# A change to a kernel

A Trainium2 kernel in Tile for eight cores. Each change is traced through the code before it is run; then its result is given, and at the end why.

## The inputs

From the reference program:

~~~python
D_MODEL = 1024
BATCH = 1
SEQ = 256
DEPTH = 2
DEC_BATCH = 1
DEC_SEQ = 1024
PAST_LEN = 128
N_MIXERS = 2
N_ATTN_LAYERS = (DEPTH + 1) // 2
N_CONV_LAYERS = DEPTH // 2
HEAD_DIM = 64
N_HEADS = D_MODEL // HEAD_DIM
N_KV_HEADS = 4
GROUP = N_HEADS // N_KV_HEADS
Q_DIM = N_HEADS * HEAD_DIM
KV_DIM = N_KV_HEADS * HEAD_DIM
QKV_DIM = Q_DIM + 2 * KV_DIM
Q_BLOCK = 128
GRID_W = 64
ROPE_AXIS_DIM = HEAD_DIM // 2
ROPE_THETA = 10000.0
CONV_WIDTH = 31
CONV_PAD = CONV_WIDTH // 2
FFN_DIM = ((8 * D_MODEL + 3 * 256 - 1) // (3 * 256)) * 256
RMS_EPS = 1e-6
LN_EPS = 1e-5
kernel_name = "hybrid_axial_gqa_conformer_encoder"
_first_inputs = setup_float32
_narrow_inputs = setup_float32
~~~

## The kernel

This version passes the check below.

~~~python
from contextlib import ExitStack
import ml_dtypes
import numpy as np
import concourse.bass as bass
import concourse.tile as tile
from concourse import mybir
BF = mybir.dt.bfloat16
F32 = mybir.dt.float32
F16 = mybir.dt.float16
F32R = mybir.dt.float32r
A = mybir.AluOpType
AF = mybir.ActivationFunctionType
AX = mybir.AxisListType
ALL = ("core_a", "core_b", "hbm")
NS, NP, T = 128, 32, 160
FF = 2816
NF = FF // 128
WS = 160
NI, NE = 98, 62
WP = 64
W = WS + WP
RING = 26
def input_shard_spec():
    return {"x_prompt": (None, ALL, None), "x_sample": (None, ALL, None)}
def _rope_table():
    inv = (np.float32(10000.0) ** (-np.arange(0, 32, 2, dtype=np.float32) / np.float32(32))).astype(np.float32)
    out = np.zeros((8, 128, 2, T), np.float32)
    d = np.arange(128) % 64
    for r in range(8):
        loc = np.concatenate([np.arange(15, 113), np.arange(15), np.arange(113, 128)])
        tok = np.concatenate([128 * r + loc, 32 * r + np.arange(NP)])
        row = (tok // 64).astype(np.float32)
        col = (tok % 64).astype(np.float32)
        for p in range(128):
            a = (row if d[p] < 32 else col) * inv[d[p] % 16]
            out[r, p, 0] = np.cos(a)
            out[r, p, 1] = np.sin(a)
    return out
def _consts():
    c = np.zeros((128, 5, 128), np.float32)
    c[:, 0, :] = np.eye(128)
    c[:, 1, :] = 1.0
    for b in range(2):
        c[64 * b : 64 * b + 64, 2, 64 * b : 64 * b + 64] = 1.0
    for m in range(128):
        if m % 32 < 16:
            c[m + 16, 3, m] = -1.0
        else:
            c[m - 16, 3, m] = 1.0
    for s in range(4):
        for k in range(8):
            if 4 * k + s < 31:
                c[4 * k + s, 4, s * 8 + k] = 1.0
        c[32 * s : 32 * s + 32, 4, 64:96] = np.eye(32)
    return c
def bc(ap, n, axis=1):
    v = ap.unsqueeze(axis)
    shp = list(v.shape)
    shp[axis] = n
    return v.broadcast_to(shp)
def kernel(tc, ins, outs):
    nc = tc.nc
    PE, DVE, ACT, POOL = nc.tensor, nc.vector, nc.scalar, nc.gpsimd
    wq_d = ins["w_qkv"][0]
    grp = [list(range(8))]
    rope_d = nc.inline_tensor(_rope_table().reshape(8, 128, 2 * T), name="rope_tab")
    const_d = nc.inline_tensor(_consts().reshape(128, 640).astype(ml_dtypes.bfloat16), name="const_tab")
    with ExitStack() as es:
        P = es.enter_context(tc.sbuf_pool(name="persist", bufs=1))
        WT = es.enter_context(tc.sbuf_pool(name="wts", bufs=1))
        PS = es.enter_context(tc.psum_pool(name="psum", bufs=8))
        at = ExitStack()
        AP_ = at.enter_context(tc.sbuf_pool(name="attn", bufs=1))
        AW = at.enter_context(tc.sbuf_pool(name="attnw", bufs=2))
        def bank():
            return PS.tile([128, 512], F32, name="bk", tag="bk", bufs=8)
        def wblk(src, c0, k0=0, nk=8, gate=None):
            t = WT.tile([128, 8, 256], BF, name="wb", tag="wb", bufs=RING)
            if gate is not None:
                DVE.tensor_copy(t[0:1, 0, 0:1], gate)
            for a, b in ((0, nk // 2), (nk // 2, nk)):
                nc.sync.dma_start(
                    out=t[:, a:b, :],
                    in_=src[128 * (k0 + a) : 128 * (k0 + b), c0 : c0 + 256].rearrange("(k p) c -> p k c", p=128),
                )
            return t
        warm = AP_.tile([128, 512], BF, name="warm")
        DVE.memset(warm[:], 0.0)
        ACT.preload_act_table_set("natural_log_exp_and_others")
        wb_ = bank()
        for _ in range(10):
            PE.matmul(wb_[:], warm[:, 0:128], warm[:], start=True, stop=True)
        xs = AP_.tile([128, 1024], BF, name="xs")
        xp = AP_.tile([32, 1024], BF, name="xp")
        cst = P.tile([128, 640], BF, name="cst")
        vrA = AP_.tile([16, 128], BF, name="vrA")
        vrB = AP_.tile([96, 128], BF, name="vrB")
        DVE.memset(vrA[:], 0.0)
        DVE.memset(vrB[:], 0.0)
        nc.sync.dma_start(out=xs[0:98, :], in_=ins["x_sample"][0, 15:113, :])
        nc.scalar.dma_start(out=cst[:], in_=const_d[:, :])
        nc.sync.dma_start(out=xs[98:113, :], in_=ins["x_sample"][0, 0:15, :])
        nc.scalar.dma_start(out=xp[:], in_=ins["x_prompt"][0])
        nc.sync.dma_start(out=xs[113:128, :], in_=ins["x_sample"][0, 113:128, :])
        nc.sync.dma_start(out=vrA[0:8, :], in_=ins["attn_norm_g"][0].rearrange("(n c) -> n c", c=128))
        for i, nm in enumerate(("q_norm_g", "k_norm_g")):
            nc.scalar.dma_start(
                out=vrA[8 + i : 9 + i, :].rearrange("p (h c) -> p h c", h=2), in_=bc(ins[nm][0:1, :], 2)
            )
        wk_ = wblk(wq_d, 1024)
        wv_ = wblk(wq_d, 1280)
        wq = [wblk(wq_d, 256 * i) for i in range(4)]
        pid_p = nc.gpsimd.partition_id()
        rope = AP_.tile([128, 2, T], F32, name="rope")
        POOL.dma_start(out=rope[:], in_=rope_d[bass.ds(pid_p, 1), :, :].rearrange("r p (a t) -> (r p) a t", a=2))
        VR = {"ag": 0, "q_norm_g": 8, "k_norm_g": 9}
        dwr = AP_.tile([32, 1024], BF, name="dwr")
        def late_loads():
            r0 = 0
            for nm, ap in (
                ("fg0", ins["ffn_norm_g"][0]),
                ("fg1", ins["ffn_norm_g"][1]),
                ("cg", ins["conv_norm_g"][0]),
                ("bin", ins["conv_b_in"][0]),
                ("dwb", ins["dw_b"][0]),
                ("lng", ins["conv_ln_g"][0]),
                ("lnb", ins["conv_ln_b"][0]),
                ("bo", ins["conv_b_out"][0]),
                ("fin", ins["final_norm_g"]),
            ):
                n = ap.shape[0] // 128
                POOL.dma_start(out=vrB[r0 : r0 + n, :], in_=ap.rearrange("(n c) -> n c", c=128))
                VR[nm] = 16 + r0
                r0 += n
            POOL.dma_start(out=dwr[0:31, :], in_=ins["dw_w"][0])
        ident = cst[:, 0:128]
        ones = cst[:, 128:256]
        blk1 = cst[:, 256:384]
        rotT = cst[:, 384:512]
        sel = cst[:, 512:544]
        rep32 = cst[:, 576:608]
        def ffn_weights(li):
            g, u = [], []
            for i in range(11):
                g.append(wblk(ins["w_gate"][li], 256 * i))
                u.append(wblk(ins["w_up"][li], 256 * i))
            d = [[wblk(ins["w_down"][li], 256 * i, k0, min(8, NF - k0)) for k0 in (0, 8, 16)] for i in range(4)]
            return g, u, d
        eps6 = P.tile([128, 2], F32, name="eps6")
        DVE.memset(eps6[:, 0:1], 1e-6)
        DVE.memset(eps6[:, 1:2], 1e-5)
        rs = AP_.tile([128, 2], F32, name="rs")
        DVE.memset(rs[:], 1.0)
        VA = AP_.tile([128, 8, 4, 65], BF, name="VA")
        VAp = AP_.tile([128, 2, 4, 65], BF, name="VAp")
        vl = AP_.tile([128, 2, 4, 65], BF, name="vl")
        DVE.memset(vl[:, :, :, 64:65], 1.0)
        x = P.tile([128, 8, T], F32, name="x")
        xg = P.tile([128, 8, T], BF, name="xg")
        sq = P.tile([128, 8, T], BF, name="sq")
        xn = AP_.tile([128, 8, T], F16, name="xn")
        junk = AP_.tile([128, 1024], BF, name="junk")
        junk2 = AP_.tile([32, 1024], BF, name="junk2")
        vec = P.tile([128, 112], F32, name="vec")
        vt = bank()
        ACT.activation(junk[:], xs[:], AF.Square, accum_out=rs[:, 0:1])
        DVE.scalar_tensor_tensor(junk2[:], xp[:], 1.0, xp[:], A.mult, A.mult, accum_out=rs[0:32, 1:2])
        def V(nm, i=0, n=1):
            return vec[:, VR[nm] + i : VR[nm] + i + n]
        tvs = []
        for hf in range(2):
            tv = bank()[:].bitcast(BF)[:, 0 : 4 * T].rearrange("p (c t) -> p c t", t=T)
            for c in range(4):
                cc = 4 * hf + c
                PE.transpose(tv[:, c, 0:NS], xs[:, 128 * cc : 128 * cc + 128], ident)
                PE.transpose(tv[:, c, NS:T], xp[:, 128 * cc : 128 * cc + 128], cst[0:32, 0:32])
            tvs.append(tv)
        PE.transpose(vt[:].bitcast(BF)[:, 0:16], vrA[:], cst[0:16, 0:16])
        DVE.tensor_copy(vec[:, 0:16], vt[:].bitcast(BF)[:, 0:16])
        for c in range(8):
            tv = tvs[c // 4][:, c % 4, :]
            if c % 2:
                ACT.activation(xn[:, c, :], tv, AF.Copy, scale=V("ag", c))
            else:
                DVE.tensor_scalar(xn[:, c, :], tv, V("ag", c), None, A.mult)
        em = AP_.tile([128, 2], F32, name="em")
        E = AP_.tile([128, T], F32R, name="E")
        DVE.tensor_scalar(em[:], rs[:], 64e-6 / 1024, 64e-12, A.mult, A.add)
        DVE.tensor_scalar(E[:], cst[:, 544:576].unsqueeze(1).broadcast_to([128, 5, 32]), 0.0, None, A.mult)
        DVE.tensor_scalar(E[:, 0:NS], ident, em[:, 0:1], None, A.mult)
        DVE.tensor_scalar(E[0:32, NS:T], cst[0:32, 0:32], em[0:32, 1:2], None, A.mult)
        ACT.activation(rs[:], rs[:], AF.Ln, bias=eps6[:, 0:1], scale=1.0 / 1024)
        ACT.activation(rs[:], rs[:], AF.Exp, scale=-0.5)
        cosq = AP_.tile([128, T], F32, name="cosq")
        sinq = AP_.tile([128, T], F32, name="sinq")
        cosk = AP_.tile([128, T], F32, name="cosk")
        rq = AP_.tile([128, 128], F32R, name="rq")
        rk = AP_.tile([128, 128], F32R, name="rk")
        blkr = AP_.tile([128, 128], F32R, name="blkr")
        onesr = AP_.tile([128, 128], F32R, name="onesr")
        POOL.tensor_copy(blkr[:], blk1)
        POOL.tensor_copy(onesr[:], ones)
        POOL.tensor_scalar(rk[:], rotT, V("k_norm_g"), None, A.mult)
        POOL.tensor_scalar(cosk[:], rope[:, 0, :], V("k_norm_g"), None, A.mult)
        POOL.tensor_scalar(rq[:], rotT, V("q_norm_g"), None, A.mult)
        POOL.tensor_scalar(cosq[:], rope[:, 0, :], V("q_norm_g"), 0.125, A.mult, A.mult)
        POOL.tensor_scalar(sinq[:], rope[:, 1, :], 0.125, None, A.mult)
        def x_resid():
            for hf in range(2):
                ACT.copy(x[:, 4 * hf : 4 * hf + 4, :], tvs[hf])
        def rstd_from(ms, out, eps_ap, scale=1.0 / 1024):
            ACT.activation(out, ms, AF.Ln, bias=eps_ap, scale=scale)
            ACT.activation(out, out, AF.Exp, scale=-0.5)
        def qk_unit(wb, tabs, out3):
            cosg, sing, rot = tabs
            pv = bank()[:, 0 : 2 * T].rearrange("p (c t) -> p c t", t=T)
            for i in range(2):
                for k in range(8):
                    PE.matmul(pv[:, i, :], wb[:, k, 128 * i : 128 * i + 128], xn[:, k, :], start=(k == 0), stop=(k == 7))
            yield
            s2 = AW.tile([128, 2, T], F32R, name="s2", tag="s2")
            ACT.activation(s2[:], pv, AF.Square)
            mv = bank()[:, 0 : 2 * T].rearrange("p (c t) -> p c t", t=T)
            PE.matmul(mv, onesr[:], bc(E[:], 2), start=True, stop=False)
            PE.matmul(mv, blkr[:], s2[:], start=False, stop=True)
            tt = AW.tile([128, 2, T], F32, name="tt", tag="tt")
            ACT.activation(tt[:], mv, AF.Ln, scale=1.0 / 64)
            ACT.activation(tt[:], tt[:], AF.Exp, scale=-0.5)
            qf = AW.tile([128, 2, T], F32R, name="qf", tag="qf")
            DVE.tensor_tensor(qf[:], pv, tt[:], A.mult)
            yield
            rv = bank()[:, 0 : 2 * T].rearrange("p (c t) -> p c t", t=T)
            PE.matmul(rv, rot[:], qf[:], start=True, stop=True)
            t1 = AW.tile([128, 2, T], F32, name="t1", tag="t1")
            POOL.tensor_tensor(t1[:], qf[:], bc(cosg[:], 2), A.mult)
            t2 = AW.tile([128, 2, T], F32, name="t2", tag="t2")
            DVE.tensor_tensor(t2[:], rv, bc(sing, 2), A.mult)
            DVE.tensor_tensor(out3, t1[:], t2[:], A.add)
        w4 = P.tile([128, 32, 8], BF, name="w4")
        def prep_vecs():
            vtb = bank()
            PE.transpose(vtb[:].bitcast(BF)[:, 0:96], vrB[:], cst[0:96, 0:96])
            DVE.tensor_copy(vec[:, 16:112], vtb[:].bitcast(BF)[:, 0:96])
            w4p = bank()
            for g in range(32):
                for s in range(4):
                    PE.matmul(
                        w4p[32 * s : 32 * s + 32, 8 * g : 8 * g + 8],
                        dwr[0:31, 32 * g : 32 * g + 32],
                        sel[0:31, 8 * s : 8 * s + 8],
                        start=True,
                        stop=True,
                        tile_position=(0, 32 * s),
                    )
            DVE.tensor_copy(w4[:], w4p[:, 0:256].rearrange("p (g k) -> p g k", k=8))
        kloc = AP_.tile([128, 2, T], F16, name="kloc")
        KT = AP_.tile([128, 8, 2, T], F16, name="KT")
        KX = AP_.tile([128, 8, 2, T], F16, name="KX")
        VP = AP_.tile([32, 8, 4, 65], BF, name="VP")
        QT = AP_.tile([128, 8, T], F16, name="QT")
        with tc.collective(replica_groups=grp, shared_outs=[KT[:], VA[:], VP[:]], sems=3) as cc:
            k_sem, v_sem, p_sem = cc.sems
            ku = qk_unit(wk_, (cosk, rope[:, 1, :], rk), kloc[:])
            next(ku)
            x_resid()
            pv = bank()
            for k in range(8):
                PE.matmul(pv[:, 0:256], xn[:, k, 0:NS], wv_[:, k, :], start=(k == 0), stop=(k == 7))
            next(ku)
            pv2 = bank()
            for k in range(8):
                PE.matmul(pv2[0:32, 0:256], xn[:, k, NS:T], wv_[:, k, :], start=(k == 0), stop=(k == 7))
            for _ in ku:
                pass
            cc.remote_dma_broadcast_einops(KT[:], kloc[:], remote_sem=k_sem, repeat="R p c t -> S p R c t")
            ACT.activation(vl[:, 0, :, 0:64], pv[:, 0:256].rearrange("p (k d) -> p k d", d=64), AF.Copy, scale=rs[:, 0:1])
            ACT.activation(
                vl[0:32, 1, :, 0:64], pv2[0:32, 0:256].rearrange("p (k d) -> p k d", d=64), AF.Copy, scale=rs[0:32, 1:2]
            )
            cc.remote_dma_broadcast_einops(VA[:], vl[:, 0], remote_sem=v_sem, repeat="R p c t -> S p R c t")
            cc.remote_dma_broadcast_einops(VP[:], vl[0:32, 1], remote_sem=p_sem, repeat="R p c t -> S p R c t")
            wo = [wblk(ins["w_o"][0], 256 * i, gate=kloc[0:1, 0, 0:1] if i == 0 else None) for i in range(4)]
            late_loads()
            qu = [qk_unit(wq[u], (cosq, sinq[:], rq), QT[:, 2 * u : 2 * u + 2, :]) for u in range(4)]
            for st in range(3 + 2):
                for u in range(4):
                    if 0 <= st - u // 2 < 3:
                        next(qu[u], None)
            prep_vecs()
            cc.wait_inc(k_sem, 16, acquire=[KT[:]])
            cc.wait_inc(v_sem, 16, acquire=[VA[:]])
            cc.wait_inc(p_sem, 16, acquire=[VP[:]])
        def kx(eng, pr, j):
            eng(KX[64 * j : 64 * j + 64, :, pr, :], KT[64 - 64 * j : 128 - 64 * j, :, pr, :])
        KTp = AP_.tile([128, 2, 8, NP], F16, name="KTp")
        KXp = AP_.tile([128, 2, 8, NP], F16, name="KXp")
        QTp = AP_.tile([128, 8, NP], F16, name="QTp")
        def prompt_copies(c):
            if c == 0:
                POOL.tensor_copy(QTp[:], QT[:, :, NS:T])
            if c in (1, 2):
                dst, src = ((KTp, KT), (KXp, KX))[c - 1]
                POOL.tensor_copy(dst[:], src[:, :, :, NS:T].rearrange("p r c t -> p c r t"))
            if c < 4:
                for R in (2 * c, 2 * c + 1):
                    POOL.tensor_copy(VAp[32 * (R % 4) : 32 * (R % 4) + 32, R // 4, :, :], VP[:, R, :, :])
        def Ks(kv, j):
            return KT if kv % 2 == j else KX
        OT = P.tile([128, 8, T], BF, name="OT")
        Ds, PTs = {}, {}
        def pass1(c):
            kv = c // 2
            nmh = AW.tile([128, 2, 2], F32, name="nmh", tag="nmh", bufs=4)
            for half in range(2):
                S = [bank(), bank()]
                for j in range(2):
                    PE.matmul(
                        S[j][:],
                        QT[64 * j : 64 * j + 64, c, 0:NS],
                        Ks(kv, j)[64 * j : 64 * j + 64, 4 * half : 4 * half + 4, kv // 2, 0:NS],
                        start=True,
                        stop=True,
                    )
                for j in range(2):
                    DVE.tensor_reduce(nmh[:, half, j : j + 1], S[j][:], AX.X, A.max, negate=True)
                yield
            D = AW.tile([128, 128], BF, name="D", tag="D", bufs=4)
            nm = AW.tile([128, 2], F32, name="nm", tag="nm", bufs=4)
            DVE.tensor_tensor(nm[:], nmh[:, 0, :], nmh[:, 1, :], A.min)
            for j in range(2):
                for h in range(2):
                    hs = slice(64 * h, 64 * h + 64)
                    POOL.tensor_tensor(
                        D[64 * j : 64 * j + 64, hs], ident[hs, hs], nm[hs, j : j + 1].broadcast_to([64, 64]), A.mult
                    )
            Ds[c] = D
        def pass2(c):
            kv = c // 2
            D = Ds[c]
            PT = AW.tile([128, 2, 8, 128], BF, name="PT", tag="PT", bufs=3)
            PTs[c] = PT
            for half in range(2):
                S = [bank(), bank()]
                for j in range(2):
                    PE.matmul(
                        S[j][:],
                        ones[64 * j : 64 * j + 64, :],
                        bc(D[64 * j : 64 * j + 64, :], 4),
                        start=True,
                        stop=False,
                    )
                for b in range(4):
                    for j in range(2):
                        PE.matmul(
                            S[j][:, 128 * b : 128 * b + 128],
                            Ks(kv, j)[64 * j : 64 * j + 64, 4 * half + b, kv // 2, 0:NS],
                            QT[64 * j : 64 * j + 64, c, 0:NS],
                            start=False,
                            stop=(b == 3),
                        )
                for j in range(2):
                    ACT.activation(
                        PT[:, j, 4 * half : 4 * half + 4, :].rearrange("p b q -> p (b q)"), S[j][:], AF.Exp
                    )
                yield
        def av(c):
            kv = c // 2
            ob = bank()
            for j in range(2):
                for kb in range(8):
                    PE.matmul(
                        ob[:, 65 * j : 65 * j + 65],
                        PTs[c][:, j, kb, :],
                        VA[:, kb, kv, :],
                        start=(kb == 0),
                        stop=(kb == 7),
                    )
            obv = ob[:, 0:130].rearrange("p (h d) -> p h d", d=65)
            rc = AW.tile([128, 2, 1], F32, name="rc", tag="rc")
            DVE.reciprocal(rc[:], obv[:, :, 64:65])
            otok = AW.tile([128, 2, 64], BF, name="otok", tag="otok")
            for j in range(2):
                ACT.activation(otok[:, j, :], obv[:, j, 0:64], AF.Copy, scale=rc[:, j, :])
            yield
            tb = bank()[:].bitcast(BF)[:, 0:128]
            PE.transpose(tb, otok[:], ident)
            ACT.copy(OT[:, c, 0:NS], tb)
        NMp = AP_.tile([128, 4], F32, name="NMp")
        Dp = AP_.tile([128, 4, 128], BF, name="Dp")
        def prompt1():
            for hf in range(2):
                Sp = bank()
                for kk in range(2):
                    kv = 2 * hf + kk
                    for j in range(2):
                        PE.matmul(
                            Sp[64 * j : 64 * j + 64, 256 * kk : 256 * kk + 256],
                            QTp[64 * j : 64 * j + 64, 2 * kv : 2 * kv + 2, :],
                            (KTp if kv % 2 == j else KXp)[64 * j : 64 * j + 64, kv // 2, :, :],
                            start=True,
                            stop=True,
                        )
                DVE.tensor_reduce(
                    NMp[:, 2 * hf : 2 * hf + 2], Sp[:].rearrange("p (k t) -> p k t", t=256), AX.X, A.max, negate=True
                )
            POOL.tensor_tensor(Dp[:], bc(ident, 4), NMp[:].unsqueeze(2).broadcast_to([128, 4, 128]), A.mult)
        PTp = AP_.tile([128, 2, 4, 2, 64], BF, name="PTp")
        optok = AP_.tile([128, 4, 64], BF, name="optok")
        def prompt2():
            S = [bank(), bank()]
            for j in range(2):
                PE.matmul(
                    S[j][:],
                    ones[64 * j : 64 * j + 64, :],
                    bc(Dp[64 * j : 64 * j + 64, :, 64 * j : 64 * j + 64], 2),
                    start=True,
                    stop=False,
                )
            for kv in range(4):
                for b in range(2):
                    for j in range(2):
                        PE.matmul(
                            S[j][:, 256 * b + 64 * kv : 256 * b + 64 * kv + 64],
                            (KTp if kv % 2 == j else KXp)[64 * j : 64 * j + 64, kv // 2, 4 * b : 4 * b + 4, :],
                            QTp[64 * j : 64 * j + 64, 2 * kv : 2 * kv + 2, :],
                            start=False,
                            stop=(kv == 3 and b == 1),
                        )
            for j in range(2):
                ACT.activation(
                    PTp[:, :, :, j, :].rearrange("p b k q -> p (b k) q"),
                    S[j][:].rearrange("p (m q) -> p m q", q=64),
                    AF.Exp,
                )
        def prompt_av():
            ob = bank()
            for kv in range(4):
                for b in range(2):
                    PE.matmul(
                        ob[:, 65 * kv : 65 * kv + 65], PTp[:, b, kv, :, :], VAp[:, b, kv, :], start=(b == 0), stop=(b == 1)
                    )
            obv = ob[:, 0:260].rearrange("p (h d) -> p h d", d=65)
            rc = AP_.tile([128, 4, 1], F32, name="rcp")
            DVE.reciprocal(rc[:], obv[:, :, 64:65])
            DVE.tensor_tensor(optok[:], obv[:, :, 0:64], rc[:].broadcast_to([128, 4, 64]), A.mult)
            tb = bank()
            for kv in range(4):
                PE.transpose(tb[:].bitcast(BF)[0:64, 128 * kv : 128 * kv + 128], optok[:, kv, :], ident)
            tv = tb[:].bitcast(BF)[0:64, 0:512].rearrange("p (k j h q) -> p k j h q", k=4, j=2, h=2)
            OTv = OT[:].rearrange("p (k h) t -> p k h t", h=2)
            for j in range(2):
                (ACT.copy if j else DVE.tensor_copy)(OTv[64 * j : 64 * j + 64, :, :, NS:T], tv[:, :, j, :, :])
        ET = mybir.EngineType
        with tc.manual_schedule(engines={ET.PE, ET.Activation, ET.DVE, ET.Pool}):
            kx(DVE.tensor_copy, 0, 1)
            kx(ACT.copy, 0, 0)
            kx(POOL.tensor_copy, 1, 1)
            kx(ACT.copy, 1, 0)
            for c in range(2):
                for _ in pass1(c):
                    pass
            avs = {}
            for c in range(8):
                g1 = pass1(c + 2) if c < 6 else iter(())
                g2 = pass2(c)
                next(g1, None)
                next(g2, None)
                if c > 1:
                    next(avs[c - 2], None)
                next(g1, None)
                next(g2, None)
                next(g1, None)
                if c > 0:
                    avs[c - 1] = av(c - 1)
                    next(avs[c - 1])
                prompt_copies(c)
                if c == 4:
                    prompt1()
                if c == 5:
                    prompt2()
                if c == 6:
                    prompt_av()
            avs[7] = av(7)
            next(avs[7])
            next(avs[6], None)
            next(avs[7], None)
        at.close()
        CP = es.enter_context(tc.sbuf_pool(name="conv", bufs=1, reuse_waits="tile"))
        FW = es.enter_context(tc.sbuf_pool(name="ffnw", bufs=2, reuse_waits="tile"))
        hT = CP.tile([128, NF, T], BF, name="hT")
        Wd = CP.tile([128, 32, 8, 32], BF, name="Wd", tag="Wd")
        U4 = CP.tile([128, 4, 8, W], BF, name="U4", tag="U4")
        ub_ = CP.tile([128, 8, W], BF, name="ubuf")
        ue = CP.tile([128, 2, 4, NE], BF, name="ue")
        EV = CP.tile([128, 2, 10, 4, NE], BF, name="EV")
        def resid_evac(pv, o0, n, lo, nt, gname):
            xv = x[:, o0 : o0 + n, lo : lo + nt]
            DVE.tensor_tensor(xv, pv, xv, A.add)
            if gname is not None:
                DVE.tensor_tensor(xg[:, o0 : o0 + n, lo : lo + nt], xv, bc(V(gname, o0, n), nt, 2), A.mult)
            ACT.activation(sq[:, o0 : o0 + n, lo : lo + nt], xv, AF.Square)
        def proj_resid(nk, lhs, rhs, gname, lo=0, nt=T):
            per = 512 // nt
            for o0 in range(0, 8, per):
                n = min(per, 8 - o0)
                pb = bank()
                for o in range(n):
                    for k in range(nk):
                        PE.matmul(
                            pb[:, nt * o : nt * o + nt],
                            lhs(k, o0 + o),
                            rhs(k)[:, lo : lo + nt],
                            start=(k == 0),
                            stop=(k == nk - 1),
                        )
                resid_evac(pb[:, 0 : nt * n].rearrange("p (c t) -> p c t", t=nt), o0, n, lo, nt, gname)
        def norm_rstd(nm):
            ms = bank()
            for c in range(8):
                PE.matmul(ms[:, 0:T], ones, sq[:, c, :], start=(c == 0), stop=(c == 7))
            r = P.tile([128, T], F32, name=nm)
            rstd_from(ms[:, 0:T], r[:], eps6[:, 0:1])
            return r
        def ffn_up(gb, ub, r):
            def mm(out, blks, ff, ks):
                for k in ks:
                    PE.matmul(
                        out,
                        blks[ff // 2][:, k, 128 * (ff % 2) : 128 * (ff % 2) + 128],
                        xg[:, k, :],
                        start=(k == 0),
                        stop=(k == 7),
                    )
            def evac(gv, uv, f0, n):
                tg = FW.tile([128, 3, T], F32, name="tg", tag="tg")
                sg = FW.tile([128, 3, T], BF, name="sg", tag="sg")
                tu = FW.tile([128, 3, T], BF, name="tu", tag="tu")
                DVE.tensor_tensor(tg[:, 0:n, :], gv, bc(r[:], n), A.mult)
                ACT.activation(sg[:, 0:n, :], tg[:, 0:n, :], AF.Silu)
                DVE.tensor_tensor(tu[:, 0:n, :], uv, bc(r[:], n), A.mult)
                DVE.tensor_tensor(hT[:, f0 : f0 + n, :], sg[:, 0:n, :], tu[:, 0:n, :], A.mult)
            S = [[bank(), bank()] for _ in range(3)]
            for ks in (range(0, 5), range(5, 8)):
                for f in range(3):
                    for gi, blks in ((0, gb), (1, ub)):
                        mm(S[f][gi][:, 0:T], blks, f, ks)
            r = r()
            for f in range(3):
                evac(S[f][0][:, 0:T].unsqueeze(1), S[f][1][:, 0:T].unsqueeze(1), f, 1)
            for f0 in range(3, NF, 3):
                n = min(3, NF - f0)
                S = [bank(), bank()]
                for gi, blks in ((0, gb), (1, ub)):
                    for f in range(n):
                        mm(S[gi][:, T * f : T * f + T], blks, f0 + f, range(8))
                gv = S[0][:, 0 : T * n].rearrange("p (c t) -> p c t", t=T)
                uv = S[1][:, 0 : T * n].rearrange("p (c t) -> p c t", t=T)
                evac(gv, uv, f0, n)
        def down_lhs(db):
            return lambda k, o: db[o // 2][k // 8][:, k % 8, 128 * (o % 2) : 128 * (o % 2) + 128]
        def wo_mm(out, o, ks):
            for k in ks:
                PE.matmul(
                    out, wo[o // 2][:, k, 128 * (o % 2) : 128 * (o % 2) + 128], OT[:, k, :], start=(k == 0), stop=(k == 7)
                )
        So = [bank() for _ in range(5)]
        for ks in (range(0, 7), range(7, 8)):
            for o in range(5):
                wo_mm(So[o][:, 0:T], o, ks)
        for o in range(5):
            resid_evac(So[o][:, 0:T].unsqueeze(1), o, 1, 0, T, "fg0")
        pb = bank()
        for o in range(3):
            wo_mm(pb[:, T * o : T * o + T], 5 + o, range(8))
        resid_evac(pb[:, 0 : 3 * T].rearrange("p (c t) -> p c t", t=T), 5, 3, 0, T, "fg0")
        POOL.memset(ub_[:, :, 158:160], 0.0)
        POOL.memset(ub_[:, :, 222:224], 0.0)
        POOL.memset(EV[:, :, 0, :, :], 0.0)
        POOL.memset(EV[:, :, 9, :, :], 0.0)
        for g in range(0, 32, 4):
            POOL.tensor_tensor(
                Wd[:, g : g + 4, :, :].rearrange("p g k c -> p (g k) c"),
                bc(rep32, 32, 1),
                w4[:, g : g + 4, :].rearrange("p g k -> p (g k)").unsqueeze(2).broadcast_to([128, 32, 32]),
                A.mult,
            )
        gb, ub, db = ffn_weights(0)
        ffn_up(gb, ub, lambda: norm_rstd("rstdf0"))
        proj_resid(NF, down_lhs(db), lambda k: hT[:, k, :], "cg")
        ci = [wblk(ins["conv_w_in"][0], 256 * i) for i in (0, 4, 1, 5, 2, 6, 3, 7)]
        co = [wblk(ins["conv_w_out"][0], 256 * i) for i in range(4)]
        pid = DVE.partition_id()
        def conv_in(out, c, gi, lo, n):
            wt = ci[2 * (c // 2) + gi]
            for k in range(8):
                PE.matmul(
                    out, wt[:, k, 128 * (c % 2) : 128 * (c % 2) + 128], xg[:, k, lo : lo + n], start=(k == 0), stop=(k == 7)
                )
        def glu(pb, c0, nc_, lo, n, dst):
            tag = FW.tile([128, nc_, 2, n], F32, name="tag", tag="tag%d" % n)
            DVE.tensor_tensor(
                tag[:].rearrange("p c g t -> p (c g) t"),
                pb[:, 0 : 2 * nc_ * n].rearrange("p (c t) -> p c t", t=n),
                bc(rcv[:, lo : lo + n], 2 * nc_),
                A.mult,
            )
            for i in range(nc_):
                th = FW.tile([128, n], F32, name="th", tag="th%d" % n, bufs=3)
                ACT.activation(th[:], tag[:, i, 1, :], AF.Sigmoid, bias=V("bin", 8 + c0 + i))
                DVE.scalar_tensor_tensor(dst(c0 + i), tag[:, i, 0, :], V("bin", c0 + i), th[:], A.add, A.mult)
        def u4_copies(hs, lo, n, shrink):
            for j in range(4):
                for s in range(4):
                    m = n - s if shrink else n
                    a = lo if shrink else lo - s
                    o_ = U4[32 * s : 32 * s + 32, j, hs, a : a + m]
                    i_ = ub_[32 * j : 32 * j + 32, hs, a + s : a + s + m]
                    if (s + j) % 4 == 1:
                        ACT.copy(o_, i_)
                    elif (s + j) % 4 == 3:
                        POOL.tensor_copy(o_, i_)
                    else:
                        DVE.tensor_copy(o_, i_)
        rcv = None
        with tc.collective(replica_groups=grp, shared_outs=[EV[:]], sems=2) as cc:
            for hf in range(2):
                pb = bank()
                for c in range(4):
                    for gi in range(2):
                        a = NE * (2 * c + gi)
                        conv_in(pb[:, a : a + NE], 4 * hf + c, gi, NI, NE)
                if hf == 0:
                    rcv = norm_rstd("rstdc")
                glu(pb, 4 * hf, 4, NI, NE, lambda c: ue[:, c // 4, c % 4, :])
                cc.remote_dma_broadcast_einops(
                    EV[:, hf, 1:9, :, :], ue[:, hf], remote_sem=cc.sems[hf], repeat="R p c t -> S p R c t"
                )
            for hf in range(2):
                hs = slice(4 * hf, 4 * hf + 4)
                for w0, e0, n in ((15, 0, 15), (128, 15, 15), (WS + 15, 30, 32)):
                    POOL.tensor_copy(ub_[:, hs, w0 : w0 + n], ue[:, hf, :, e0 : e0 + n])
            for c in range(0, 8, 2):
                pb = bank()
                for i in range(2):
                    for gi in range(2):
                        a = NI * (2 * i + gi)
                        conv_in(pb[:, a : a + NI], c + i, gi, 0, NI)
                glu(pb, c, 2, 0, NI, lambda c: ub_[:, c, 30 : 30 + NI])
                if c % 4 == 2:
                    u4_copies(slice(c - 2, c + 2), 15, 128, False)
            for hf in range(2):
                cc.wait_inc(cc.sems[hf], 16, acquire=[EV[:, hf]])
        for c in range(8):
            POOL.tensor_scalar(x[:, c, :], x[:, c, :], V("bo", c), None, A.add)
        for hf in range(2):
            hs = slice(4 * hf, 4 * hf + 4)
            left = EV[:, hf, bass.ds(pid, 1), :, :].rearrange("p r c t -> p (r c) t")
            right = EV[:, hf, bass.ds(pid + 2, 1), :, :].rearrange("p r c t -> p (r c) t")
            DVE.tensor_copy(ub_[:, hs, 0:15], left[:, :, 15:30])
            DVE.tensor_copy(ub_[:, hs, 143:158], right[:, :, 0:15])
            DVE.tensor_copy(ub_[:, hs, WS : WS + 15], left[:, :, 47:62])
            DVE.tensor_copy(ub_[:, hs, WS + 47 : WS + 62], right[:, :, 30:45])
            u4_copies(hs, 0, 15, True)
            u4_copies(hs, 143, 80, False)
        v = CP.tile([128, 8, T], BF, name="v")
        v2 = CP.tile([128, 8, T], BF, name="v2")
        z = CP.tile([128, 8, T], BF, name="z")
        mu = P.tile([128, T], F32, name="mu")
        var = P.tile([128, T], F32, name="var")
        def depthwise(lo, nt, segs):
            for c0 in range(0, 8, 4):
                pb = bank()
                for c in range(4):
                    for o, n, off in segs:
                        b0 = nt * c + o
                        for k in range(8):
                            for j in range(4):
                                PE.matmul(
                                    pb[32 * j : 32 * j + 32, b0 : b0 + n],
                                    Wd[:, 4 * (c0 + c) + j, k, :],
                                    U4[:, j, c0 + c, off + 4 * k : off + 4 * k + n],
                                    start=(k == 0),
                                    stop=(k == 7),
                                    tile_position=(0, 32 * j),
                                )
                vv = v[:, c0 : c0 + 4, lo : lo + nt]
                DVE.tensor_tensor(
                    vv, pb[:, 0 : 4 * nt].rearrange("p (c t) -> p c t", t=nt), bc(V("dwb", c0, 4), nt, 2), A.add
                )
                ACT.activation(v2[:, c0 : c0 + 4, lo : lo + nt], vv, AF.Square)
            st = bank()
            for i, src in enumerate((v, v2)):
                for c in range(8):
                    PE.matmul(
                        st[:, nt * i : nt * i + nt], ones, src[:, c, lo : lo + nt], start=(c == 0), stop=(c == 7)
                    )
            m, r = mu[:, lo : lo + nt], var[:, lo : lo + nt]
            DVE.tensor_scalar(m, st[:, 0:nt], 1.0 / 1024, None, A.mult)
            DVE.tensor_tensor(r, m, m, A.mult)
            DVE.scalar_tensor_tensor(r, st[:, nt : 2 * nt], 1.0 / 1024, r, A.mult, A.subtract)
        def ln_apply(lo, nt):
            m, r = mu[:, lo : lo + nt], var[:, lo : lo + nt]
            for c in range(0, 8, 2):
                d = FW.tile([128, 2, nt], F32, name="d", tag="d%d" % nt)
                DVE.tensor_tensor(d[:], v[:, c : c + 2, lo : lo + nt], bc(m, 2), A.subtract)
                DVE.tensor_tensor(d[:], d[:], bc(r, 2), A.mult)
                for i in range(2):
                    ACT.activation(
                        z[:, c + i, lo : lo + nt], d[:, i, :], AF.Silu, bias=V("lnb", c + i), scale=V("lng", c + i)
                    )
        depthwise(0, NI, ((0, NI, 15),))
        depthwise(NI, NE, ((0, 15, 0), (15, 15, 113), (30, 32, WS)))
        rstd_from(var[:], var[:], eps6[:, 1:2], scale=1.0)
        for lo, nt in ((0, NI), (NI, NE)):
            ln_apply(lo, nt)
            proj_resid(
                8, lambda k, o: co[o // 2][:, k, 128 * (o % 2) : 128 * (o % 2) + 128], lambda k: z[:, k, :], "fg1", lo, nt
            )
        gb, ub, db = ffn_weights(1)
        ffn_up(gb, ub, lambda: norm_rstd("rstdf1"))
        EYs = (CP.tile([128, 8, 1024], BF, name="EYI", tag="Wd"), CP.tile([128, 8, 1024], BF, name="EYE", tag="U4"))
        rt = P.tile([128, 2], F32, name="rt")
        yo = CP.tile([128, 2, 1024], BF, name="yo")
        regs = ((0, NI), (NI, NE))
        with tc.collective(replica_groups=grp, shared_outs=[EYs[0][:], EYs[1][:]], sems=2) as cc:
            for ri, (lo, nt) in enumerate(regs):
                proj_resid(NF, down_lhs(db), lambda k: hT[:, k, :], "fin", lo, nt)
                tb = [bank()[:].bitcast(BF) for _ in range(1)]
                ms = bank()
                for c in range(8):
                    PE.matmul(ms[0:nt, 0:1], sq[:, c, lo : lo + nt], ones[:, 0:1], start=(c == 0), stop=(c == 7))
                rstd_from(ms[0:nt, 0:1], rt[0:nt, ri : ri + 1], eps6[0:nt, 0:1])
                for c in range(8):
                    PE.transpose(tb[0][0:nt, 128 * c : 128 * c + 128], xg[:, c, lo : lo + nt], ident)
                DVE.tensor_scalar(yo[0:nt, ri, 0:512], tb[0][0:nt, 0:512], rt[0:nt, ri : ri + 1], None, A.mult)
                ACT.activation(yo[0:nt, ri, 512:1024], tb[0][0:nt, 512:1024], AF.Copy, scale=rt[0:nt, ri : ri + 1])
                cc.remote_dma_broadcast_einops(
                    EYs[ri][0:nt], yo[0:nt, ri], remote_sem=cc.sems[ri], repeat="R p f -> S p R f"
                )
            for ri in range(2):
                cc.wait_inc(cc.sems[ri], 16, acquire=[EYs[ri][:]])
        so = outs[1][0].rearrange("(r p) f -> p r f", p=128)
        po = outs[0][0].rearrange("(r p) f -> p r f", p=32)
        nc.sync.dma_start(out=so[15:64], in_=EYs[0][0:49])
        nc.scalar.dma_start(out=so[64:113], in_=EYs[0][49:98])
        nc.sync.dma_start(out=so[0:15], in_=EYs[1][0:15])
        nc.scalar.dma_start(out=so[113:128], in_=EYs[1][15:30])
        nc.sync.dma_start(out=po, in_=EYs[1][30:62])
~~~

## The check

Each version is built for the chip and then run in the instruction-level simulator with its race detector on. The run must end, and the outputs must be finite and agree with the reference within bounds. A version can fail by a data race, a semaphore race, a deadlock, NaN or inf, wrong values, a read of memory that it has not written, or a refusal by the build. The simulator fills memory that was never written with NaN and refuses most reads of bytes that still belong to an earlier tile. Tile gives a tile its slot at its first write; tiles of one tag take their slots in the order in which the code first writes them, while other ready work may be reordered; a deadlock over slots is found when the kernel is built.

## Change 1, to the kernel above

~~~diff
--- before.py
+++ after.py
@@ -209,6 +209,7 @@
             for hf in range(2):
                 ACT.copy(x[:, 4 * hf : 4 * hf + 4, :], tvs[hf])
         def rstd_from(ms, out, eps_ap, scale=1.0 / 1024):
+            ACT.preload_act_table_set("natural_log_exp_and_others")
             ACT.activation(out, ms, AF.Ln, bias=eps_ap, scale=scale)
             ACT.activation(out, out, AF.Exp, scale=-0.5)
         def qk_unit(wb, tabs, out3):
@@ -237,22 +238,23 @@
             DVE.tensor_tensor(t2[:], rv, bc(sing, 2), A.mult)
             DVE.tensor_tensor(out3, t1[:], t2[:], A.add)
         w4 = P.tile([128, 32, 8], BF, name="w4")
+        dwT = AP_.tile([128, 8, 32], BF, name="dwT")
+        POOL.memset(dwT[:], 0.0)
         def prep_vecs():
             vtb = bank()
             PE.transpose(vtb[:].bitcast(BF)[:, 0:96], vrB[:], cst[0:96, 0:96])
             DVE.tensor_copy(vec[:, 16:112], vtb[:].bitcast(BF)[:, 0:96])
-            w4p = bank()
-            for g in range(32):
-                for s in range(4):
-                    PE.matmul(
-                        w4p[32 * s : 32 * s + 32, 8 * g : 8 * g + 8],
-                        dwr[0:31, 32 * g : 32 * g + 32],
-                        sel[0:31, 8 * s : 8 * s + 8],
-                        start=True,
-                        stop=True,
-                        tile_position=(0, 32 * s),
-                    )
-            DVE.tensor_copy(w4[:], w4p[:, 0:256].rearrange("p (g k) -> p g k", k=8))
+            dtb = bank()[:].bitcast(BF)[:, 0:256].rearrange("p (c t) -> p c t", t=32)
+            for c in range(8):
+                PE.transpose(dtb[:, c, 0:31], dwr[0:31, 128 * c : 128 * c + 128], cst[0:31, 0:31])
+            ACT.copy(dwT[:, :, 0:31], dtb[:, :, 0:31])
+            w4v = w4[:].rearrange("p (c j) k -> p j c k", j=4)
+            for j in range(4):
+                for sh in range(4):
+                    POOL.tensor_copy(
+                        w4v[32 * sh : 32 * sh + 32, j, :, :],
+                        dwT[32 * j : 32 * j + 32].rearrange("p c (k s) -> p s c k", s=4)[:, sh],
+                    )
         kloc = AP_.tile([128, 2, T], F16, name="kloc")
         KT = AP_.tile([128, 8, 2, T], F16, name="KT")
         KX = AP_.tile([128, 8, 2, T], F16, name="KX")
@@ -608,19 +610,19 @@
                 th = FW.tile([128, n], F32, name="th", tag="th%d" % n, bufs=3)
                 ACT.activation(th[:], tag[:, i, 1, :], AF.Sigmoid, bias=V("bin", 8 + c0 + i))
                 DVE.scalar_tensor_tensor(dst(c0 + i), tag[:, i, 0, :], V("bin", c0 + i), th[:], A.add, A.mult)
-        def u4_copies(hs, lo, n, shrink):
+        def u4_copies(hs):
+            i = 0
             for j in range(4):
-                for s in range(4):
-                    m = n - s if shrink else n
-                    a = lo if shrink else lo - s
-                    o_ = U4[32 * s : 32 * s + 32, j, hs, a : a + m]
-                    i_ = ub_[32 * j : 32 * j + 32, hs, a + s : a + s + m]
-                    if (s + j) % 4 == 1:
+                for sh in range(4):
+                    o_ = U4[32 * sh : 32 * sh + 32, j, hs, 0 : W - 2 - sh]
+                    i_ = ub_[32 * j : 32 * j + 32, hs, sh : W - 2]
+                    if i in (2, 7, 12):
                         ACT.copy(o_, i_)
-                    elif (s + j) % 4 == 3:
+                    elif i in (4, 9, 14):
                         POOL.tensor_copy(o_, i_)
                     else:
                         DVE.tensor_copy(o_, i_)
+                    i += 1
         rcv = None
         with tc.collective(replica_groups=grp, shared_outs=[EV[:]], sems=2) as cc:
             for hf in range(2):
@@ -646,8 +648,6 @@
                         a = NI * (2 * i + gi)
                         conv_in(pb[:, a : a + NI], c + i, gi, 0, NI)
                 glu(pb, c, 2, 0, NI, lambda c: ub_[:, c, 30 : 30 + NI])
-                if c % 4 == 2:
-                    u4_copies(slice(c - 2, c + 2), 15, 128, False)
             for hf in range(2):
                 cc.wait_inc(cc.sems[hf], 16, acquire=[EV[:, hf]])
         for c in range(8):
@@ -660,62 +660,70 @@
             DVE.tensor_copy(ub_[:, hs, 143:158], right[:, :, 0:15])
             DVE.tensor_copy(ub_[:, hs, WS : WS + 15], left[:, :, 47:62])
             DVE.tensor_copy(ub_[:, hs, WS + 47 : WS + 62], right[:, :, 30:45])
-            u4_copies(hs, 0, 15, True)
-            u4_copies(hs, 143, 80, False)
-        v = CP.tile([128, 8, T], BF, name="v")
-        v2 = CP.tile([128, 8, T], BF, name="v2")
+            u4_copies(hs)
+        ND = WS + NP
+        v = CP.tile([128, 8, ND], BF, name="v")
+        v2 = CP.tile([128, 8, ND], BF, name="v2")
         z = CP.tile([128, 8, T], BF, name="z")
-        mu = P.tile([128, T], F32, name="mu")
-        var = P.tile([128, T], F32, name="var")
-        def depthwise(lo, nt, segs):
-            for c0 in range(0, 8, 4):
-                pb = bank()
-                for c in range(4):
-                    for o, n, off in segs:
-                        b0 = nt * c + o
-                        for k in range(8):
-                            for j in range(4):
-                                PE.matmul(
-                                    pb[32 * j : 32 * j + 32, b0 : b0 + n],
-                                    Wd[:, 4 * (c0 + c) + j, k, :],
-                                    U4[:, j, c0 + c, off + 4 * k : off + 4 * k + n],
-                                    start=(k == 0),
-                                    stop=(k == 7),
-                                    tile_position=(0, 32 * j),
-                                )
-                vv = v[:, c0 : c0 + 4, lo : lo + nt]
-                DVE.tensor_tensor(
-                    vv, pb[:, 0 : 4 * nt].rearrange("p (c t) -> p c t", t=nt), bc(V("dwb", c0, 4), nt, 2), A.add
-                )
-                ACT.activation(v2[:, c0 : c0 + 4, lo : lo + nt], vv, AF.Square)
-            st = bank()
-            for i, src in enumerate((v, v2)):
-                for c in range(8):
-                    PE.matmul(
-                        st[:, nt * i : nt * i + nt], ones, src[:, c, lo : lo + nt], start=(c == 0), stop=(c == 7)
-                    )
-            m, r = mu[:, lo : lo + nt], var[:, lo : lo + nt]
-            DVE.tensor_scalar(m, st[:, 0:nt], 1.0 / 1024, None, A.mult)
-            DVE.tensor_tensor(r, m, m, A.mult)
-            DVE.scalar_tensor_tensor(r, st[:, nt : 2 * nt], 1.0 / 1024, r, A.mult, A.subtract)
-        def ln_apply(lo, nt):
-            m, r = mu[:, lo : lo + nt], var[:, lo : lo + nt]
-            for c in range(0, 8, 2):
-                d = FW.tile([128, 2, nt], F32, name="d", tag="d%d" % nt)
-                DVE.tensor_tensor(d[:], v[:, c : c + 2, lo : lo + nt], bc(m, 2), A.subtract)
-                DVE.tensor_tensor(d[:], d[:], bc(r, 2), A.mult)
-                for i in range(2):
+        mu = P.tile([128, ND], F32, name="mu")
+        var = P.tile([128, ND], F32, name="var")
+        st = [bank(), bank()]
+        for c0 in range(0, 8, 2):
+            pb = bank()
+            for c in range(2):
+                for k in range(8):
+                    for j in range(4):
+                        PE.matmul(
+                            pb[32 * j : 32 * j + 32, ND * c : ND * c + ND],
+                            Wd[:, 4 * (c0 + c) + j, k, :],
+                            U4[:, j, c0 + c, 4 * k : 4 * k + ND],
+                            start=(k == 0),
+                            stop=(k == 7),
+                            tile_position=(0, 32 * j),
+                        )
+            vv = v[:, c0 : c0 + 2, :]
+            DVE.tensor_tensor(vv, pb[:, 0 : 2 * ND].rearrange("p (c t) -> p c t", t=ND), bc(V("dwb", c0, 2), ND, 2), A.add)
+            DVE.tensor_tensor(v2[:, c0 : c0 + 2, :], vv, vv, A.mult)
+            for c in range(2):
+                for i, src in enumerate((v, v2)):
+                    PE.matmul(st[i][:, 0:ND], ones, src[:, c0 + c, :], start=(c0 + c == 0), stop=(c0 + c == 7))
+        DVE.tensor_scalar(mu[:], st[0][:, 0:ND], 1.0 / 1024, None, A.mult)
+        DVE.tensor_tensor(var[:], mu[:], mu[:], A.mult)
+        DVE.scalar_tensor_tensor(var[:], st[1][:, 0:ND], 1.0 / 1024, var[:], A.mult, A.subtract)
+        rstd_from(var[:], var[:], eps6[:, 1:2], scale=1.0)
+        ACT.preload_act_table_set("silu_and_others")
+        for c in range(0, 8, 2):
+            d = FW.tile([128, 2, ND], F32, name="d", tag="d", bufs=2)
+            DVE.tensor_tensor(d[:], v[:, c : c + 2, :], bc(mu[:], 2), A.subtract)
+            DVE.tensor_tensor(d[:], d[:], bc(var[:], 2), A.mult)
+            for i in range(2):
+                for lo, n, w0 in ((0, NS, 0), (NS, NP, WS)):
                     ACT.activation(
-                        z[:, c + i, lo : lo + nt], d[:, i, :], AF.Silu, bias=V("lnb", c + i), scale=V("lng", c + i)
-                    )
-        depthwise(0, NI, ((0, NI, 15),))
-        depthwise(NI, NE, ((0, 15, 0), (15, 15, 113), (30, 32, WS)))
-        rstd_from(var[:], var[:], eps6[:, 1:2], scale=1.0)
-        for lo, nt in ((0, NI), (NI, NE)):
-            ln_apply(lo, nt)
-            proj_resid(
-                8, lambda k, o: co[o // 2][:, k, 128 * (o % 2) : 128 * (o % 2) + 128], lambda k: z[:, k, :], "fg1", lo, nt
+                        z[:, c + i, lo : lo + n], d[:, i, w0 : w0 + n], AF.Silu, bias=V("lnb", c + i), scale=V("lng", c + i)
+                    )
+        def co_mm(out, o, k):
+            PE.matmul(
+                out, co[o // 2][:, k, 128 * (o % 2) : 128 * (o % 2) + 128], z[:, k, :], start=(k == 0), stop=(k == 7)
             )
+        def co_evac(pv, o0, n):
+            for lo, m, t0 in ((0, 98, 15), (98, 15, 0), (113, 47, 113)):
+                xv = x[:, o0 : o0 + n, lo : lo + m]
+                DVE.tensor_tensor(xv, pv[:, :, t0 : t0 + m], xv, A.add)
+            xv = x[:, o0 : o0 + n, :]
+            DVE.tensor_tensor(xg[:, o0 : o0 + n, :], xv, bc(V("fg1", o0, n), T, 2), A.mult)
+            ACT.activation(sq[:, o0 : o0 + n, :], xv, AF.Square)
+        So = [bank() for _ in range(4)]
+        for k in range(8):
+            for o in range(4):
+                co_mm(So[o][:, 0:T], o, k)
+        for o in range(4):
+            co_evac(So[o][:, 0:T].unsqueeze(1), o, 1)
+        for o in range(4, 8, 2):
+            pb = bank()
+            for i in range(2):
+                for k in range(8):
+                    co_mm(pb[:, T * i : T * i + T], o + i, k)
+            co_evac(pb[:, 0 : 2 * T].rearrange("p (c t) -> p c t", t=T), o, 2)
         gb, ub, db = ffn_weights(1)
         ffn_up(gb, ub, lambda: norm_rstd("rstdf1"))
         EYs = (CP.tile([128, 8, 1024], BF, name="EYI", tag="Wd"), CP.tile([128, 8, 1024], BF, name="EYE", tag="U4"))
~~~

### Trace

1. Hunks in diff order.
 - `rstd_from`: a table preload on ACT before the Ln.
 - `prep_vecs`: new tile `dwT` [128,8,32] (pool `attn`), one bank `dtb`, 8 transposes, 1 ACT copy and 16 POOL copies into `w4`. The 128 selector matmuls go.
 - `u4_copies`: one sweep per half, columns `0 : W - 2 - sh`. The early call inside the collective and the two edge calls go.
 - Depthwise: `v`, `v2`, `mu`, `var` are 192 wide (`ND`), `st` takes two banks, and `pb` holds two chunks.
 - LayerNorm apply: `d` has one tag, and `z` is now in natural token order.
 - Output projection: `co_mm`/`co_evac` permute columns back into `x`.

2. Are the preloads legal? `"natural_log_exp_and_others"` is already loaded in the prologue, and Ln and Exp share it. The name `"silu_and_others"` is not confirmed by any line; the Trainium skill lists some sets but not this one. Neither call touches memory. This leaves a small open risk only.

3. `PE.transpose(dtb[:, c, 0:31], dwr[0:31, ...], cst[0:31, 0:31])`: input is [31,128], output [128,31] bf16, chunk c starting at byte 64c. The Trainium skill's PSUM page says a 2-byte transpose with an odd count writes words in pairs and zeroes the half-word after the last element. That is column 31 of the same chunk, and `ACT.copy(dwT[:, :, 0:31], dtb[:, :, 0:31])` never reads it. Starts are 4-byte aligned, so columns 0..30 land correctly. Closed.

4. Does `w4` hold the same values? The old form gave w4[32s+i, g, k] = dw[4k+s, 32g+i]. In the new one `w4v` maps g = 4c+j, and `dwT[32j+i, c, 4k+sh]` is channel 128c+32j+i = 32g+i at tap 4k+sh. First trip j=0, sh=0 gives taps 0,4,..,28. Last trip j=3, sh=3 gives taps 3,..,31; tap 31 is the zero from `POOL.memset(dwT[:], 0.0)`. Shapes are [32,8,8] both sides, SBUF to SBUF on POOL, with starts at multiples of 32. The memset, the ACT copy and the POOL reads are ordered by Tile through `dwT`. Equal.

5. Space in the conv phase, in bytes per partition.
 - Pool `conv`: hT 7040, Wd 16384, the U4 slot 16384 (sized by EYE), ub_ 3584, ue 992, EV 9920, v and v2 6144, z 2560, yo 4096. Sum 67104.
 - `ffnw`: tg, sg, tu 7680; tag tiles 3968+3136; th 744+1176; d 3072. Sum 19776.
 - `persist`: cst 1280, eps6 8, x 5120, xg 2560, sq 2560, vec 448, w4 512, OT 2560, three rstd 1920, mu and var 1536, rt 8. Sum 18512.
 - Weights: 26 × 4096 = 106496.
 - Total 211888; 32-byte padding adds about 150. The limit is about 208 KiB, about 212,800.
 It fits, with under 1 KiB to spare. The attention pools gain only `dwT`, 512 bytes, and their total is smaller.

6. Who writes `ub_` before the sweep? Columns 0:15 left halo, 15:30 tokens 0..14, 30:128 by `glu`, 128:143, 143:158 right halo, 158:160 memset, 160:175, 175:207, 207:222, then 222:224 memset. Every column 0..223 is written, so `ub_[..., sh : W - 2]` reads only written bytes. The lengths agree: 222−sh on both sides. Closed for the source.

7. Which columns of `U4` are written, and which are read? W = 160+64 = 224. `U4[32 * sh : 32 * sh + 32, j, hs, 0 : W - 2 - sh]` writes:
 - sh=0: columns 0..221;
 - sh=1: 0..220;
 - sh=2: 0..219;
 - sh=3: 0..218.
 The read is `U4[:, j, c0 + c, 4 * k : 4 * k + ND]`, all 128 partitions. ND = 160+32 = 192. For k=0 it is columns 0..191, for k=4 16..207, for k=7 28..219. Does any group fall short? At sh=3 the last written column is 218, while k=7 reads 219. Partitions 96..127, column 219, are read for every j and chunk without being written.

8. Check against the removed code: `u4_copies(hs, 143, 80, False)` with s=3 wrote `a = 140`, m = 80, so columns 140..219, from `ub_` up to column 222, one of the zeros memset at 222:224. The old last read was off 160 + 28 + 32 = 220 exclusive. So the old code covered column 219 exactly; the new sweep stops at source column 221 and loses it. The miss is real, not an off-by-one in step 7.

9. Can it be harmless? The weight at sh=3, k=7 is tap 31, which is zero, so finite stale bytes would multiply away. But the read still happens, and zero times NaN is NaN. The affected output column is 219−28 = 191, which is prompt token 31 (160+31), used by `z` with `w0 = WS`. It therefore reaches an output.

10. What lies in those bytes? `U4` belongs to pool `conv`, opened after `at.close()`, so it occupies space given back by the attention pools, which covered roughly 75 KiB of tiles. Column 219 occurs at 32 places, 448 bytes apart, across about 14 KiB. Some of these almost surely hold attention data on partitions 96..127, and the simulator refuses most reads of such bytes. Any that were never written would be NaN. No later write in `U4` touches column 219; `EYE` takes the slot only after.

11. Remaining places.
 - `pb` uses 384 of 512 columns, and its two chunks accumulate one after the other. The statistics accumulate in separate banks `st[0]`, `st[1]`, so no `first_mm` clears another open group. Ten `bank()` calls do not need more than 8 live at once: st 2 plus rotating pb.
 - `co_evac` maps x columns 0..97 to tokens 15..112, 98..112 to 0..14, and 113..159 straight. This matches the `xs` load order.
 - v columns 128..159 are unused by `z`.
 - The `d` tiles rotate over two slots normally.

12. Forecast: the first failure is the first k=7 depthwise matmul reading `U4` column 219 on partitions 96..127, which no copy writes on any schedule. The bytes are leftover attention tiles or never written. A refusal of that read ranks first; NaN in prompt token 31 is the alternative if the bytes count only as NaN. The tight space and the unseen table name rank well below.

Verdict before the run: it reads memory that it has not written, or goes out of bounds (chance of passing: 4 in 100).

### Result

The version read memory that it had not written, or went out of bounds.

~~~text
concourse.bass_interp.WorkerFailure: Worker process crashed during simulation: 1 (exit code 1), 2 (exit code 1), 3 (exit code 1), 4 (exit code 1), 5 (exit code 1), 6 (exit code 1), 7 (exit code 1), 8 (exit code 1)
Worker 1 raised RuntimeError: Attempt to read data for sbuf tensor U4_1173 (id: 136) accessed memory that's potentially conflicting with
- sinq_217 (line 195, id: 35)
(The other workers' errors are in this exception's `raised`, and on stderr.)
~~~

## Trying a fix

Step 7 found it: at `sh` = 3 the copies end at column 218, while k = 7 reads `U4` column 219. Worker 1's message names `U4_1173`, whose bytes there still count as `sinq_217`, an attention tile. Ending the source at `W - 1` supplies column 219 from the memset zeros.

~~~diff
--- before.py
+++ after.py
@@ -615,6 +615,6 @@
             for j in range(4):
                 for sh in range(4):
-                    o_ = U4[32 * sh : 32 * sh + 32, j, hs, 0 : W - 2 - sh]
-                    i_ = ub_[32 * j : 32 * j + 32, hs, sh : W - 2]
+                    o_ = U4[32 * sh : 32 * sh + 32, j, hs, 0 : W - 1 - sh]
+                    i_ = ub_[32 * j : 32 * j + 32, hs, sh : W - 1]
                     if i in (2, 7, 12):
                         ACT.copy(o_, i_)
~~~

Group 3 now writes columns 0 to 219 from source columns 3 to 222. Column 222 is one of the zeros at 222:224, and the other groups reach past 219. Lengths stay equal at 223 - sh, and no tile or bank is added. The remaining risk is a hidden fault in the LayerNorm, the column permutation or the new `w4` path; their indices recount correctly, so it weighs little. Chance of passing: 90 in 100.

The patched version passed the check.

The patched version passed, which confirms the missing column and rules out a hidden second fault on the simulator, though it was not run on a chip. The patch cures the fault: every row group now has column 219 written from `ub_`. It gives up nothing of the change; each copy is one column longer, and the printed code shows no other place to mend.

## Why change 1 failed

The rule that decides the case comes from the check's text: most reads of bytes that still belong to an earlier tile are refused, and this matmul's read is one of them, whatever weight they would be multiplied by. `U4` lies in space returned by `at.close()`, so a column that no copy writes stays with the attention phase.

Before the change these lines were protected by `u4_copies(hs, 143, 80, False)`, whose source ran up to `ub_` column 222, one column further than the new sweep's.

On a chip (not run), the stale column meets tap 31, whose weight is zero in `w4`. Finite leftovers give the right product, but leftovers whose bits read as bf16 NaN or inf would spoil prompt token 31, so harm depends on the bytes.

The trace in hindsight. Steps 7 and 8 decided it, and both hold. Step 3 holds: the output free size is set by the input's 31 partitions, so the count is odd and the zeroed half-word is column 31 of the same chunk. Step 11's "Ten `bank()` calls" is a miscount: the depthwise makes six (two for `st`, four for `pb`) and the output projection six more (four for `So`, two for `pb`). Its conclusion that eight slots suffice stands, since the version was built without a deadlock over slots.

The result settles step 10's doubt: the refused bytes belong to an attention tile. The patched version keeps both preloads and the pool sizes, so its pass also settles step 2's guess about the unseen table name and step 5's tight sum, as far as the build and the simulator go. Step 9's NaN route was not reached.

To carry over. When staggered shifted copies are merged into one sweep whose length shrinks with the shift, compare the shortest row group's last written column with the last column the consumer reads across all partitions, even where its weight is zero.
